# Hybrid layer: feed-forward, gated delta recurrence and softmax attention, feed-forward

A Trainium2 kernel in raw Bass, and a series of changes to it. Each change is traced through the code, then its result is given.

The kernel runs one layer of 512 tokens by 1024 channels: a feed-forward stage, a mixer that merges a gated delta recurrence with an ALiBi softmax attention, an output projection and a second feed-forward stage. The sync engine streams weight slabs through a ring of four slots, and the scalar and vector engines split each slab into a high and a low part. The tensor engine multiplies the parts into the eight PSUM banks, while the pool engine makes constants, squares and masked matrices. Each engine runs its own instruction stream, and named semaphores alone order producers and consumers across engines. Buffers share fixed SBUF offsets and PSUM banks, so the same counts also guard reuse.

## The inputs

The reference program's inputs, by name, type and shape:

~~~text
x: float32 [1, 512, 1024]
ffn1_pre_w: float32 [1, 1024]
ffn1_w_gate: float32 [1, 1024, 2816]
ffn1_w_up: float32 [1, 1024, 2816]
ffn1_w_down: float32 [1, 2816, 1024]
ffn1_post_w: float32 [1, 1024]
mix_pre_w: float32 [1, 1024]
w_in: float32 [1, 1024, 5640]
dn_conv_w: float32 [1, 4, 1536]
dn_a_log: float32 [1, 4]
dn_dt_bias: float32 [1, 4]
dn_norm_w: float32 [1, 128]
w_branch_dn: float32 [1, 512, 1024]
w_branch_mb: float32 [1, 512, 1024]
w_out: float32 [1, 1024, 1024]
mix_post_w: float32 [1, 1024]
ffn2_pre_w: float32 [1, 1024]
ffn2_w_gate: float32 [1, 1024, 2816]
ffn2_w_up: float32 [1, 1024, 2816]
ffn2_w_down: float32 [1, 2816, 1024]
ffn2_post_w: float32 [1, 1024]
~~~

## The kernel

This version passes the check below. Parts that the changes do not touch are left out, as marked.

~~~python
from contextlib import ExitStack
import concourse.bass as bass
from concourse import mybir
F32 = mybir.dt.float32
F32R = mybir.dt.float32r
ALU = mybir.AluOpType
ACT = mybir.ActivationFunctionType
AX = mybir.AxisListType
P = 128
T, D, FF = 512, 1024, 2816
NT, NK, NF = T // P, D // P, FF // P
H, HD = 4, 128
C = 64
MH, MD = 8, 64
EPS = 1e-6
DNW, MBW = H * HD, MH * MD
COL_Z = 3 * DNW
COL_BA = COL_Z + DNW
COL_MBQ = COL_BA + 2 * H
COL_MBV = COL_MBQ + 2 * MBW
COL_GDN = COL_MBV + MBW
COL_GMB = COL_GDN + D
RING = 4
AHEAD = 2
N_FFN = 3 * NF
S_QKV = N_FFN
S_SIDE = S_QKV + 12
S_GATE = S_SIDE + 16
S_BRANCH = S_GATE + 16
S_OUT = S_BRANCH + NK
S_FFN2 = S_OUT + NK
N_SLABS = S_FFN2 + N_FFN
SIDE = ([("qk", j, COL_MBQ + j * P) for j in range(4)] + [("z", j, COL_Z + j * P) for j in range(4)]
        + [("qk", j, COL_MBQ + j * P) for j in range(4, 8)] + [("v", j, COL_MBV + j * P) for j in range(4)])
N_UNITS = MH * NT
STEPS = [[] for _ in range(64)]
for _m in range(N_UNITS + 3):
    STEPS[6 + _m * (58 - 6) // (N_UNITS + 3)].append(_m)
SQUARES = {9: 0, 11: 1, 13: 2, 16: 3}
DN_CLOSE = {19 + t: t for t in range(4)}
MB_CLOSE = {29: (0, 1), 30: (2,), 31: (3,)}
BRANCH_BANKS = (6, 0)
ROW_BANKS = (5, 2, 4, 3)
LEVELS = 6
FINS = (0, NF, NF + NK)
KB = 1024
TURNED = [(i, hf) for hf in range(2) for i in range(2)] + [(i, hf) for i in (2, 3) for hf in range(2)]
SEMAPHORES = """slab_hi slab_lo slab_used const_in const_made ffn_silu ffn_act
split_hi split_lo y_ready y_square y_root y_inverse y_scaled x_done x_square x_root x_inverse h_done
h_turned hT_hi hT_lo wpost_in wpre_in wpre_first x_kept x_back ba_hi ba_lo ba_summed ba_kept ba_ready convw_ready convw_done
exp_b beta_sum beta_ready dt_added dt_neg dt_min exp_t ln_t relu_t g_sum g_ready a_exp a_neg sums_ready
gc_ready last_diff decay_tok beta_exp chunk_decay
conv_start conv_tap conv_done qkv_done sq_made sq_hi_made sq_lo_made sq_summed col_made qk_root qk_inverse qk_scale iv_split sel_made qk_rows qk_done
vT_ready v_done z_done mbqk_done mbvT_done mbv_turned mbv_done
gb_ready diff_made eg_made qdec_done neg_made pos_made decay_row decay_col kk_ready qk_ready amat_done
dec_masked attn_done kT_ready kbe_done kdec_done
level_made turned_0 x0_made xc_made y_mat q_ready q_copied dy_ready dx_ready x_mat x_blocks
wt_ready wt_done u_ready u_done
ws_ready vnew_done kv_ready s_done o_ready o_done o_square o_sum o_root o_inverse o_scaled
oT_ready o_gated oT_hi oT_lo
s_ready s_biased s_max p_done pT_ready pT_copied pv_ready p_inverse mb_done gate_kept
gate_dn gate_mb merge_dn merge_mb merge_done out_done""".split()
def hybrid_layer(nc, x_in, ffn, w_in, conv_w, a_log, dt_bias, dn_norm_w, w_dn, w_mb, w_out, norms, out):
    ctx = ExitStack()
    with ctx:
        sem = {n: ctx.enter_context(nc.semaphore(n)) for n in SEMAPHORES}
        raw_in = [ctx.enter_context(nc.semaphore(f"raw_in{i}")) for i in range(RING)]
        x_in_sem = [ctx.enter_context(nc.semaphore(f"x_in{i}")) for i in range(NT)]
        base = nc.sbuf_base + (-nc.sbuf_base) % 32
        def at(name, kb, shape, dt=F32):
            return nc.alloc_sbuf_tensor_at(name, shape, dt, offset=base + int(kb * KB))
# ... lines 72 to 96 left out
        x_rt = at("x_rt", 104.875, [P, 3, NT])
        x_iv = at("x_iv", 104.9375, [P, 3, NT])
        dtb = at("dtb", 105, [P, H])
        alog = at("alog", 105.03125, [P, H])
        nega = at("nega", 105.0625, [P, H])
        nega2 = at("nega2", 105.09375, [P, H])
        qscale = at("qscale", 105.125, [8, 1])
        sel = at("sel", 105.15625, [8, 8], F32R)
        wba_raw = at("wba_raw", 105.25, [P, NK, 8])
        one_col_r = at("one_col_r", 105.25, [P, 8, 8], F32R)
        wba_hi = at("wba_hi", 105.5, [P, NK, 8], F32R)
        wba_lo = at("wba_lo", 105.75, [P, NK, 8], F32R)
        small = at("small", 206, [P, 28, NT * H])
        a_hi = at("a_hi", 182, [P, RING, T], F32R)
        a_lo = at("a_lo", 190, [P, RING, T], F32R)
        x = at("x", 106, [P, NT, D])
        hnat = at("hnat", 122, [P, 2, D])
        junk = at("junk", 130, [P, D])
        fact = at("fact", 134, [P, NF * T])
# ... lines 116 to 120 left out
        attnT = at("attnT", 122, [P, NT, T])
        kdec = at("kdec", 130, [P, NT, T])
        qkT = at("qkT", 138, [P, 2 * H, T])
        v = at("v", 154, [P, NT, DNW])
        zT = at("zT", 162, [P, H, T])
        mbqk = at("mbqk", 170, [P, 8, T])
        mbv = at("mbv", 186, [P, NT, MBW])
        cacc = at("cacc", 194, [P, 2, T])
        sq = at("sq", 198, [P, 2, T])
        sq_lo = at("sq_lo", 198, [P, 2, T], F32R)
        sq_hi = at("sq_hi", 202, [P, 2, T], F32R)
        qk_rt = at("qk_rt", 84, [8, T])
        qk_iv = at("qk_iv", 86, [8, T])
        baT = at("baT", 86, [2 * H, T])
        iv_hi = at("iv_hi", 92, [8, T], F32R)
        iv_lo = at("iv_lo", 94, [8, T], F32R)
        vT = at("vT", 88, [P, 2, T])
        amat = at("amat", 194, [P, 2 * H, P])
        cmat = at("cmat", 198, [P, 2 * H, P])
        x_bd = at("x_bd", 84, [P, 2 * H, P])
# ... lines 141 to 157 left out
        x_keep = nc.dram_tensor("x_keep", (T, D), F32, kind="Internal").ap()
        ps = ctx.enter_context(nc.psum_tensor("ps", [P, 8, T], F32))
        (BETA0, BETA1, BETA, DTA, DTN, DTM, EXPT, LNT, RELU, GSUM, G, GC, LASTD, DECT, EGC, BEG,
         CD0, CD1, OSS, ORT, OIV) = range(21)
        PM, PS, PI = 21, 23, 25
        def row(r, n=1):
            return small[:, r:r + n, :].rearrange("p a b -> p (a b)")
        def row_th(r):
            return small[:, r, :].rearrange("p (t h) -> p t h", h=H)
        def heads(ap):
            return ap.rearrange("p (h d) -> p h d", h=H)
        def per_head(r, t, n=1):
            return small[:, r, t * H:(t + n) * H].unsqueeze(2).to_broadcast([P, n * H, HD])
        def over(ap, n):
            return ap.unsqueeze(1).to_broadcast([P, n, ap.shape[-1]])
        def banks(b, n=2):
            return ps[:, b:b + n, :].rearrange("p b (h d) -> p (b h) d", d=P)
        def ybank(i):
            return 2 * i
# ... lines 177 to 181 left out
        def slab(first, j, i=0):
            return first + j + 4 * i, (first + j) % RING, (first + j) // RING + i
        block = ctx.enter_context(nc.Block())
        @block.sync
        def _(sp):
            def load(number, slot, src, dst=None):
                if dst is None:
                    dst, src = (a.rearrange("p (h n) -> p h n", h=2) for a in (raw[:, slot, :], src))
                m = dst.shape[1] // 2
                for hf in range(2):
                    sp.dma_start(dst[:, hf * m:(hf + 1) * m, :], src[:, hf * m:(hf + 1) * m, :]).then_inc(raw_in[slot], 16)
# ... lines 193 to 199 left out
            def ffn_loads(f, s0):
                wg, wu, wd = ffn[f]
                def pair(i, first=False):
                    for j in range(4):
                        if first and 0 < j < 3:
                            load_x(j + 1)
                        s, slot, _ = slab(s0, j, i)
                        free(s, first)
                        load(s, slot, col_tile((wg, wu)[j % 2], (2 * i + j // 2) * P), k_view(slot))
                pair(0, f == 0)
                with sp.Fori(1, NF // 2) as i:
                    pair(i)
                def down(j, i=0):
                    s, slot, _ = slab(s0 + 2 * NF, j, i)
                    free(s)
                    load(s, slot, wd[bass.ds((j + 4 * i) * P, P), :])
                down(0)
                with sp.Fori(0, (NF - 2) // 4) as i:
                    for j in range(1, 5):
                        down(j, i)
                down(NF - 1)
            def load_x(i):
                sp.dma_start(x[:, i, :], x_in[i * P:(i + 1) * P, :]).then_inc(x_in_sem[i], 16)
            load_x(0)
            load_x(1)
# ... lines 225 to 234 left out
            for n in range(NK):
# ... lines 236 to 238 left out
                for b, w in enumerate((w_dn, w_mb)):
                    src = w[:, n * P:(n + 1) * P].rearrange("(k p) n -> p k n", p=P)
                    sp.dma_start(v2[:, b], src).then_inc(raw_in[slot], 16)
            for k in range(NK):
                s, slot, _ = slab(S_OUT, k)
                free(s)
                load(s, slot, w_out[k * P:(k + 1) * P, :])
            ffn_loads(1, S_FFN2)
            for i in range(NT):
                for q in range(2):
                    cs = slice(q * T, (q + 1) * T)
                    sp.wait_ge(sem["x_done"], 2 * NT + 2 * i + q + 1)
                    sp.dma_start(out[i * P:(i + 1) * P, cs], x[:, i, cs]).then_inc(sem["out_done"], 16)
            sp.wait_ge(sem["out_done"], 16 * 2 * NT)
        def split_hi(act, number, slot, use, first=False):
            act.wait_ge(raw_in[slot], 32 * (use + 1))
            if not first:
                act.wait_ge(sem["slab_used"], number - RING + 1)
            act.activation(w_hi[:, slot, :], raw[:, slot, :], ACT.Copy).then_inc(sem["slab_hi"], 1)
        def split_lo(dve, number, slot, use):
            dve.wait_ge(sem["slab_hi"], number + 1)
            dve.tensor_tensor(w_lo[:, slot, :], raw[:, slot, :], w_hi[:, slot, :].bitcast(F32),
                              ALU.subtract).then_inc(sem["slab_lo"], 1)
        @block.gpsimd
        def _(pool):
# ... lines 264 to 277 left out
            pool.dma_start(convw_rows[:], conv_w.rearrange("k (j p) -> (k j) p", p=P)).then_inc(sem["const_in"], 16)
            pool.dma_start(wpost[:], norms[0][1].partition_broadcast(P)).then_inc(sem["wpost_in"], 16)
            const(pool.tensor_tensor(ident_c[:], ident[:, 0:C], ident[:, C:P], ALU.add))
            const(pool.memset(upper[:], 1.0))
# ... lines 282 to 309 left out
            pool.wait_ge(sem["h_done"], NT)
            pool.dma_start(wpre[:], norms[1][0].partition_broadcast(P)).then_inc(sem["wpre_in"], 16)
            pool.wait_ge(sem["h_done"], 2 * NT)
            pool.dma_start(x_keep.rearrange("(t p) d -> p t d", p=P), x[:]).then_inc(sem["x_kept"], 16)
            for j in range(8):
                pool.wait_ge(sem["qkv_done"], j + 1)
                if j >= 2:
                    pool.wait_ge(sem["sq_summed"], j - 1)
                pool.tensor_tensor(sq[:, j % 2, :], qkT[:, j, :], qkT[:, j, :], ALU.mult).then_inc(sem["sq_made"], 1)
                pool.wait_ge(sem["sq_hi_made"], j + 1)
                pool.tensor_tensor(sq_lo[:, j % 2, :], sq[:, j % 2, :], sq_hi[:, j % 2, :].bitcast(F32),
                                   ALU.subtract).then_inc(sem["sq_lo_made"], 1)
            for pair in range(2):
                for l in range(LEVELS):
                    pool.wait_ge(sem["amat_done"], pair + 1)
                    if l == 1:
                        pool.wait_ge(sem["turned_0"], pair + 1)
                        pool.wait_ge(sem["x0_made"], pair + 1)
                    elif l > 1:
                        pool.wait_ge(sem["q_ready"], 5 * pair + l - 1)
                    pool.tensor_tensor(cmat[:], amat[:], over(level[:, l, :], 2 * H), ALU.mult).then_inc(sem["level_made"], 1)
            pool.wait_ge(sem["pv_ready"], MH)
            pool.dma_start(wpost[:], norms[1][1].partition_broadcast(P)).then_inc(sem["wpost_in"], 16)
            pool.wait_ge(sem["merge_done"], NK)
            pool.dma_start(wpre[:], norms[2][0].partition_broadcast(P)).then_inc(sem["wpre_in"], 16)
            pool.wait_ge(sem["x_kept"], 16)
            pool.wait_ge(sem["slab_used"], S_OUT)
            pool.dma_start(x[:], x_keep.rearrange("(t p) d -> p t d", p=P)).then_inc(sem["x_back"], 16)
            pool.wait_ge(sem["x_done"], 2 * NT)
            pool.dma_start(wpost[:], norms[2][1].partition_broadcast(P)).then_inc(sem["wpost_in"], 16)
        @block.scalar
        def _(act):
            A = act.activation
            ahead = [0]
            def hi_next(first=False):
                if ahead[0] < N_SLABS:
                    s, slot, use = slab(ahead[0], 0)
# ... lines 347 to 359 left out
            def pre(st, i):
                if st:
                    act.wait_ge(sem["x_done"], (st - 1) * NT + i + 1)
                    act.wait_ge(sem["y_square"], (st - 1) * NT + i + 1)
                else:
                    act.wait_ge(x_in_sem[i], 16)
                    if i == 0:
                        act.wait_ge(sem["const_made"], 2)
                if i:
                    act.wait_ge(sem["x_square"], st * NT + i)
                A(junk[:], x[:, i, :], ACT.Square, accum_out=x_ss[:, st, i:i + 1]).then_inc(sem["x_square"], 1)
                act.wait_ge(sem["x_square"], st * NT + i + 1)
                A(x_rt[:, st, i:i + 1], x_ss[:, st, i:i + 1], ACT.Sqrt, scale=1.0 / D, bias=eps1[:]).then_inc(sem["x_root"], 1)
# ... lines 373 to 397 left out
            def ffn_stage(f, s0):
                def tile(i, j):
                    if isinstance(i, int) and i == j == 0:
                        ahead[0] = s0 + RING
                    else:
                        for q in range(2):
                            split_hi(act, *slab(s0, AHEAD + 2 * j + q, i))
                    act.wait_ge(sem["slab_used"], s0 + 4 * i + 2 * j + 1)
                    if not (isinstance(i, int) and i == 0 and f == 0):
                        act.wait_ge(sem["ffn_act"], f * NF + 2 * i + j - 1)
                    A(silu[:, j, :], ps[:, 2 * j, :], ACT.Silu).then_inc(sem["ffn_silu"], 1)
                for j in range(2):
                    tile(0, j)
                with act.Fori(1, NF // 2 - 1) as i:
                    for j in range(2):
                        tile(i, j)
                if f == 0:
                    act.wait_ge(sem["const_in"], 16 * N_ROWS)
                    A(wba_hi[:], wba_raw[:], ACT.Copy).then_inc(sem["ba_hi"], 1)
                    A(sel[:], ident[0:8, 0:8], ACT.Copy).then_inc(sem["sel_made"], 1)
                    A(nega[:], alog[:], ACT.Exp).then_inc(sem["a_exp"], 1)
                tile(NF // 2 - 1, 0)
                act.wait_ge(sem["ffn_act"], f * NF + NF - 2)
                split_act(a_hi, fact[:, 0:T], 0)
                tile(NF // 2 - 1, 1)
                act.wait_ge(sem["ffn_act"], (f + 1) * NF)
                s1 = s0 + 2 * NF
                def step(j, i=0):
                    k = j + 4 * i
                    if not isinstance(k, int) or k + AHEAD < NF:
                        split_hi(act, *slab(s1, j + AHEAD, i))
                    act.wait_ge(sem["slab_used"], s1 + k - 2)
                    A(a_hi[:, (j + 1) % RING, :], fact[:, bass.ds((k + 1) * T, T)], ACT.Copy).then_inc(sem["split_hi"], 1)
                step(0)
                with act.Fori(0, (NF - 2) // 4 - 1) as i:
                    for j in range(1, 5):
                        step(j, i)
                for k in range(NF - 5, NF - 1):
                    step(k)
                ahead[0] = s1 + NF
# ... lines 438 to 443 left out
            def finish_qkv(j):
                act.wait_ge(sem["conv_done"], j + 1)
                if j >= 10:
                    act.wait_ge(sem["vT_ready"], j - 9)
                dst = qkT[:, j, :] if j < 8 else vT[:, j % 2, :]
                A(dst, cacc[:, j % 2, :], ACT.Silu).then_inc(sem["qkv_done"], 1)
            ab = ps[:, 4, 0:NT * 8].rearrange("p (t c) -> p t c", c=8)
            for j in range(12):
                if j >= 2:
                    hi_next()
                if j:
                    finish_qkv(j - 1)
                act.wait_ge(sem["slab_used"], S_QKV + j + 1)
                if j >= 2:
                    act.wait_ge(sem["qkv_done"], j - 1)
                A(cacc[:, j % 2, :], ps[:, j % 4, :], ACT.Copy, scale=convw[:, 3, j:j + 1]).then_inc(sem["conv_start"], 1)
                if 1 <= j <= 8:
                    act.wait_ge(sem["sq_made"], j)
                    A(sq_hi[:, (j - 1) % 2, :], sq[:, (j - 1) % 2, :], ACT.Copy).then_inc(sem["sq_hi_made"], 1)
                if j == 0:
                    act.wait_ge(sem["ba_lo"], 1)
                    A(one_col_r[:], one_col[:], ACT.Copy).then_inc(sem["col_made"], 1)
                if j == 3:
                    act.wait_ge(sem["ba_summed"], 1)
                    A(baT[:], ps[0:2 * H, 6, :], ACT.Copy).then_inc(sem["ba_kept"], 1)
                if j == 6:
                    act.wait_ge(sem["ba_ready"], 1)
                    A(row_th(BETA0), ab[:, :, 0:H], ACT.Exp, scale=-1.0).then_inc(sem["exp_b"], 1)
                if j == 7:
                    act.wait_ge(sem["dt_min"], 1)
                    A(row(EXPT), row(DTM), ACT.Exp).then_inc(sem["exp_t"], 1)
                    act.wait_ge(sem["exp_t"], 1)
                    A(row(LNT), row(EXPT), ACT.Ln, bias=1.0).then_inc(sem["ln_t"], 1)
                if j == 10:
                    act.wait_ge(sem["qk_scale"], 1)
                    A(iv_hi[:], qk_iv[:], ACT.Copy).then_inc(sem["iv_split"], 1)
                if j == 9:
                    act.wait_ge(sem["sq_summed"], 8)
                    A(qk_rt[:], ps[0:8, 5, :], ACT.Sqrt, bias=eps1[0:8, :]).then_inc(sem["qk_root"], 1)
            finish_qkv(11)
            act.wait_ge(sem["beta_ready"], 1)
            act.wait_ge(sem["gc_ready"], 1)
            A(row(EGC), row(GC), ACT.Exp).then_inc(sem["decay_tok"], 1)
# ... lines 487 to 489 left out
            def side_post(n):
# ... lines 491 to 493 left out
                if kind == "qk":
                    A(mbqk[:, j, :], y, ACT.Copy, scale=(float(MD) ** -0.5 if j < 4 else 1.0)).then_inc(sem["mbqk_done"], 1)
                elif kind == "z":
                    A(zT[:, j, :], y, ACT.Silu).then_inc(sem["z_done"], 1)
                else:
                    if j:
                        act.wait_ge(sem["mbv_turned"], j)
                    A(mbvT[:], y, ACT.Copy).then_inc(sem["mbvT_done"], 1)
            def side(f):
                if f % 2 == 0:
# ... lines 504 to 541 left out
            def units(g):
                for m in STEPS[g]:
                    if 2 <= m < N_UNITS + 2:
                        w = ((m - 2) % NT + 1) * P
                        act.wait_ge(sem["pT_ready"], m - 1)
                        A(probT[:, m % 2, 0:w], ps[:, 7, 0:w], ACT.Copy).then_inc(sem["pT_copied"], 1)
                    if m < N_UNITS:
                        w = (m % NT + 1) * P
                        act.wait_ge(sem["s_max"], m + 1)
                        A(logit[:, m % 3, 0:w], logit[:, m % 3, 0:w], ACT.Exp, bias=row(PM, 2)[:, m:m + 1],
                          accum_out=row(PS, 2)[:, m:m + 1]).then_inc(sem["p_done"], 1)
            for f in range(32):
# ... lines 554 to 580 left out
                for t in MB_CLOSE.get(f, ()):
                    act.wait_ge(sem["oT_ready"], NT + t + 1)
                    A(omb_hi[:, :, t * P:(t + 1) * P], ps[:, 2 + t, :].rearrange("p (k n) -> p k n", k=4),
                      ACT.Copy).then_inc(sem["oT_hi"], 1)
            gate_post(15)
            def split_merged(k):
# ... lines 587 to 605 left out
        def _(dve):
            ahead = [0]
            def lo_next():
                if ahead[0] < N_SLABS:
                    split_lo(dve, *slab(ahead[0], 0))
                    ahead[0] += 1
            def post(st, i):
                y = ps[:, ybank(i):ybank(i) + 2, :]
                dve.wait_ge(sem["y_root"], st * NT + i + 1)
                dve.reciprocal(y_iv[:, st, i:i + 1], y_rt[:, st, i:i + 1]).then_inc(sem["y_inverse"], 1)
                dve.wait_ge(sem["y_inverse"], st * NT + i + 1)
                dve.wait_ge(sem["wpost_in"], 16 * (st + 1))
                parts = 2 if st == 2 else 1
                if st or i:
                    dve.wait_ge(sem["x_done"], st * NT + parts * i)
                if i == 0 and st == 1:
                    dve.wait_ge(sem["x_back"], 16)
                w = D // parts
                for q in range(parts):
                    yq = y if parts == 1 else y[:, q:q + 1, :]
                    dve.scalar_tensor_tensor(scaled[:, q * w:(q + 1) * w].rearrange("p (a b) -> p a b", b=T), yq, y_iv[:, st, i:i + 1],
                                             wpost[:, q * w:(q + 1) * w].rearrange("p (a b) -> p a b", b=T), ALU.mult,
                                             ALU.mult).then_inc(sem["y_scaled"], 1)
                for q in range(parts):
                    dve.wait_ge(sem["y_scaled"], st * NT + parts * i + q + 1)
                    dve.tensor_tensor(x[:, i, q * w:(q + 1) * w], x[:, i, q * w:(q + 1) * w], scaled[:, q * w:(q + 1) * w],
                                      ALU.add).then_inc(sem["x_done"], 1)
            def pre(st, i):
                dve.wait_ge(sem["x_root"], st * NT + i + 1)
                dve.reciprocal(x_iv[:, st, i:i + 1], x_rt[:, st, i:i + 1]).then_inc(sem["x_inverse"], 1)
                dve.wait_ge(sem["x_inverse"], st * NT + i + 1)
                if i == 0:
                    if st:
                        dve.wait_ge(sem["wpre_in"], 16 * st)
                    else:
                        dve.wait_ge(sem["wpre_first"], 16)
                if i >= 2 or st:
                    dve.wait_ge(sem["h_turned"], 2 * (st * NT + i - 1))
                dve.scalar_tensor_tensor(hnat[:, i % 2, :], x[:, i, :], x_iv[:, st, i:i + 1], wpre[:],
                                         ALU.mult, ALU.mult).then_inc(sem["h_done"], 1)
            def turned(st, i, hf):
                dve.wait_ge(sem["hT_hi"], st * NT * 2 + TURNED.index((i, hf)) + 1)
                dst = (slice(None), slice(4 * hf, 4 * hf + 4), slice(i * P, (i + 1) * P))
                dve.tensor_tensor(hT_lo[dst], ps[:, ybank(i) + hf, :].rearrange("p (k n) -> p k n", k=4),
                                  hT_hi[dst].bitcast(F32), ALU.subtract).then_inc(sem["hT_lo"], 1)
            def boundary(post_st, pre_st):
                for i in range(NT):
# ... lines 653 to 715 left out
            ab = ps[:, 4, 0:NT * 8].rearrange("p (t c) -> p t c", c=8)
            def betas():
                dve.wait_ge(sem["exp_b"], 1)
                dve.tensor_tensor(row_th(DTA), ab[:, :, H:2 * H], dtb[:].unsqueeze(1).to_broadcast([P, NT, H]), ALU.add).then_inc(sem["dt_added"], 1)
                dve.tensor_scalar(row(BETA1), row(BETA0), 1.0, None, ALU.add).then_inc(sem["beta_sum"], 1)
                dve.wait_ge(sem["dt_added"], 1)
                dve.tensor_scalar(row(DTN), row(DTA), -1.0, None, ALU.mult).then_inc(sem["dt_neg"], 1)
                dve.wait_ge(sem["dt_neg"], 1)
                dve.tensor_tensor(row(DTM), row(DTA), row(DTN), ALU.min).then_inc(sem["dt_min"], 1)
                dve.wait_ge(sem["beta_sum"], 1)
                dve.reciprocal(row(BETA), row(BETA1)).then_inc(sem["beta_ready"], 1)
                dve.tensor_scalar(row(RELU), row(DTA), 0.0, None, ALU.max).then_inc(sem["relu_t"], 1)
                dve.wait_ge(sem["a_exp"], 1)
                dve.tensor_scalar(nega2[:], nega[:], -1.0, None, ALU.mult).then_inc(sem["a_neg"], 1)
            def decays():
                dve.wait_ge(sem["relu_t"], 1)
                dve.wait_ge(sem["ln_t"], 1)
                dve.tensor_tensor(row(GSUM), row(RELU), row(LNT), ALU.add).then_inc(sem["g_sum"], 1)
                dve.wait_ge(sem["g_sum"], 1)
                dve.wait_ge(sem["a_neg"], 1)
                dve.tensor_tensor(row_th(G), row_th(GSUM), nega2[:].unsqueeze(1).to_broadcast([P, NT, H]), ALU.mult).then_inc(sem["g_ready"], 1)
            for j in range(12):
                if j >= 2:
                    lo_next()
                if j == 10:
                    dve.wait_ge(sem["qk_root"], 1)
                    dve.reciprocal(qk_iv[:], qk_rt[:]).then_inc(sem["qk_inverse"], 1)
                    dve.wait_ge(sem["qk_inverse"], 1)
                    dve.tensor_scalar(qk_iv[:], qk_iv[:], qscale[:, 0:1], None, ALU.mult).then_inc(sem["qk_scale"], 1)
                dve.wait_ge(sem["conv_start"], j + 1)
                for k in range(1, 4):
                    acc = cacc[:, j % 2, k:T]
                    dve.scalar_tensor_tensor(acc, ps[:, j % 4, 0:T - k], convw[:, 3 - k, j:j + 1], acc, ALU.mult,
                                             ALU.add).then_inc(sem["conv_done" if k == 3 else "conv_tap"], 1)
                    if k < 3:
                        dve.wait_ge(sem["conv_tap"], 2 * j + k)
                if j == 6:
                    betas()
                if j == 7:
                    decays()
                if j == 10:
                    dve.wait_ge(sem["sums_ready"], 1)
                    dve.tensor_copy(row(GC), ps[:, 4, 64:80]).then_inc(sem["gc_ready"], 1)
                    dve.wait_ge(sem["gc_ready"], 1)
                    dve.tensor_tensor(row(LASTD), ps[:, 4, 80:96], row(GC), ALU.subtract).then_inc(sem["last_diff"], 1)
                if j == 11:
                    dve.wait_ge(sem["iv_split"], 1)
                    dve.tensor_tensor(iv_lo[:], qk_iv[:], iv_hi[:].bitcast(F32), ALU.subtract).then_inc(sem["iv_split"], 1)
                    v_heads(0)
                    v_heads(1)
# ... lines 766 to 773 left out
            def qk_norm(j):
                dve.wait_ge(sem["qk_rows"], j + 1)
                dve.tensor_tensor(qkT[:, j, :], qkT[:, j, :], ps[:, ROW_BANKS[j % 4], :], ALU.mult).then_inc(sem["qk_done"], 1)
            side(0)
            for j in range(4):
# ... lines 779 to 784 left out
            dve.wait_ge(sem["decay_tok"], 1)
            dve.tensor_tensor(row(BEG), row(EGC), row(BETA), ALU.mult).then_inc(sem["beta_exp"], 1)
            for pair in range(2):
                f = 2 + 15 * pair
# ... lines 789 to 873 left out
            def units(g):
                for m in STEPS[g]:
                    if m < N_UNITS:
                        h, i = divmod(m, NT)
                        w = (i + 1) * P
                        dve.wait_ge(sem["s_ready"], m + 1)
                        if m >= 3:
                            dve.wait_ge(sem["pT_ready"], m - 2)
                        slope = 2.0 ** (-8.0 * (h + 1) / MH)
                        dve.scalar_tensor_tensor(logit[:, m % 3, 0:w], alibi[:, T - w:T], slope, ps[:, 5, 0:w],
                                                 ALU.mult, ALU.add).then_inc(sem["s_biased"], 1)
                        dve.wait_ge(sem["s_biased"], m + 1)
                        dve.tensor_reduce(row(PM, 2)[:, m:m + 1], logit[:, m % 3, 0:w], AX.X, ALU.max, negate=True).then_inc(sem["s_max"], 1)
                    if m >= NT + 2 and m % NT == 2:
                        mb_out(m // NT - 1)
            for f in range(32):
# ... lines 890 to 896 left out
                if f < 16 and f % 2 == 0:
# ... lines 898 to 903 left out
                    else:
                        dve.wait_ge(sem["ws_ready"], c)
                        dve.tensor_tensor(vnew[r, :], v[r, t, :], ps[r, 2 + hf, :], ALU.subtract).then_inc(sem["vnew_done"], 1)
                elif f < 15:
                    dve.wait_ge(sem["kv_ready"], c + 1)
                    if c == 0:
                        dve.tensor_copy(state[:], ps[:, 4, :]).then_inc(sem["s_done"], 1)
                    else:
                        dve.wait_ge(sem["s_done"], c)
                        for h in range(H):
                            hs = slice(h * HD, (h + 1) * HD)
                            cd = row(CD0 + hf)[:, t * H + h:t * H + h + 1]
                            ins = dve.scalar_tensor_tensor(state[:, hs], state[:, hs], cd, ps[:, 4, hs], ALU.mult, ALU.add)
                        ins.then_inc(sem["s_done"], 1)
                units(2 * f + 1)
                if f in SQUARES:
                    t = SQUARES[f]
                    dve.wait_ge(sem["o_square"], t + 1)
                    dve.tensor_reduce(small[:, OSS, t * H:(t + 1) * H], heads(prod[:, t % 2, :]), AX.X, ALU.add).then_inc(sem["o_sum"], 1)
                if f == 18:
                    dve.wait_ge(sem["o_root"], 1)
                    dve.reciprocal(row(OIV), row(ORT)).then_inc(sem["o_inverse"], 1)
                    dve.wait_ge(sem["o_inverse"], 1)
                if 18 <= f < 18 + NT:
                    t = f - 18
                    dve.tensor_tensor(heads(v[:, t, :]), heads(v[:, t, :]), per_head(OIV, t), ALU.mult).then_inc(sem["o_scaled"], 1)
                if f in DN_CLOSE:
                    t = DN_CLOSE[f]
                    dve.wait_ge(sem["oT_ready"], t + 1)
                    dve.wait_ge(sem["z_done"], 4)
                    if t >= 2:
                        dve.wait_ge(sem["oT_lo"], t - 1)
                    else:
                        dve.wait_ge(sem["o_sum"], NT)
                    dve.scalar_tensor_tensor(heads(prod[:, t % 2, :]), heads(ps[:, 2 + t % 2, :]), normw[:, 0:1],
                                             zT[:, :, t * P:(t + 1) * P], ALU.mult, ALU.mult).then_inc(sem["o_gated"], 1)
                    dve.wait_ge(sem["oT_hi"], t + 1)
                    dve.tensor_tensor(odn_lo[:, :, t * P:(t + 1) * P], heads(prod[:, t % 2, :]),
                                      odn_hi[:, :, t * P:(t + 1) * P].bitcast(F32), ALU.subtract).then_inc(sem["oT_lo"], 1)
                for t in MB_CLOSE.get(f, ()):
                    dve.wait_ge(sem["oT_hi"], NT + t + 1)
                    dve.tensor_tensor(omb_lo[:, :, t * P:(t + 1) * P], heads(ps[:, 2 + t, :]),
                                      omb_hi[:, :, t * P:(t + 1) * P].bitcast(F32), ALU.subtract).then_inc(sem["oT_lo"], 1)
            def split_merged(k):
                split_act(m_hi, m_lo, merged[:, k * T:(k + 1) * T], FINS[1] + k + 1, k % RING)
            for n in range(NK):
# ... lines 950 to 953 left out
                if n:
                    dve.wait_ge(sem["merge_done"], n)
                dve.tensor_tensor(prod[:, 0, :], gates[2 * n][:], ps[:, b, :], ALU.mult).then_inc(sem["merge_dn"], 1)
                dve.wait_ge(sem["gate_mb"], n + 1)
                dve.tensor_tensor(prod[:, 1, :], gates[2 * n + 1][:], ps[:, b + 1, :], ALU.mult).then_inc(sem["merge_mb"], 1)
                dve.wait_ge(sem["merge_mb"], n + 1)
                dve.tensor_tensor(merged[:, n * T:(n + 1) * T], prod[:, 0, :], prod[:, 1, :], ALU.add).then_inc(sem["merge_done"], 1)
                if n >= 5:
                    split_merged(n - 5)
# ... lines 963 to 972 left out
        def _(pe):
            def products(out, pairs, first=True, last=True):
                n = len(pairs)
                for k, (s_hi, s_lo, m_hi, m_lo) in enumerate(pairs):
                    pe.matmul(out, s_hi, m_hi, start=first and k == 0, stop=False)
                    pe.matmul(out, s_hi, m_lo, start=False, stop=False)
                    mm = pe.matmul(out, s_lo, m_hi, start=False, stop=last and k == n - 1)
                return mm
            def kslice(slot, k):
                return w_hi[:, slot, k * P:(k + 1) * P], w_lo[:, slot, k * P:(k + 1) * P]
            def project(bank, slot):
                return products(ps[:, bank, :], [(*kslice(slot, k), hT_hi[:, k, :], hT_lo[:, k, :]) for k in range(NK)])
# ... lines 985 to 993 left out
            def opening(st, s0):
                for m in range(2):
                    cs = slice(m * 2 * P, (m + 1) * 2 * P)
                    for q in range(4):
                        s, slot, _ = slab(s0, q)
                        pe.wait_ge(sem["slab_lo"], s + 1)
                        for hf in range(2):
                            if q == 0:
                                pe.wait_ge(sem["hT_lo"], 2 * st * NT + (2 * (hf + 1) if m == 0 else 2 * NT))
                            mm = products(ps[:, q, cs], [(*kslice(slot, k), hT_hi[:, k, cs], hT_lo[:, k, cs])
                                                         for k in range(4 * hf, 4 * hf + 4)], hf == 0, hf == 1)
                        if m:
                            mm.then_inc(sem["slab_used"], 1)
                        elif q % 2 == 0:
                            turn(st, 2 + q // 2)
# ... lines 1009 to 1036 left out
            def ffn_stage(f, s0):
                def tile(i, j):
                    for q, name in enumerate(("ffn_silu", "ffn_act")):
                        s, slot, _ = slab(s0, 2 * j + q, i)
                        pe.wait_ge(sem["slab_lo"], s + 1)
                        pe.wait_ge(sem[name], f * NF + 2 * i + j - 1)
                        project(2 * j + q, slot).then_inc(sem["slab_used"], 1)
                with pe.Fori(1, NF // 2) as i:
                    for j in range(2):
                        tile(i, j)
                s1, n, a = s0 + 2 * NF, FINS[2 * f] + 1, (a_hi, a_lo)
                s, slot, _ = slab(s1, 0)
                pe.wait_ge(sem["split_lo"], n)
                pe.wait_ge(sem["slab_lo"], s + 1)
                if f == 0:
                    pe.wait_ge(sem["convw_done"], 1)
                for i in (2, 3, 0, 1):
                    if i < 2:
                        pe.wait_ge(sem["ffn_act"], (f + 1) * NF - 1 + i)
                    mm = tile_product(a, 0, slot, i, True, False)
                mm.then_inc(sem["slab_used"], 1)
                with pe.Fori(0, (NF - 5) // 4) as i:
                    for j in range(1, 5):
                        contract(a, *slab(s1, j, i)[:2], j % RING, n + j + 4 * i)
                for k in range((NF - 5) // 4 * 4 + 1, NF - 4):
                    contract(a, *slab(s1, k)[:2], k % RING, n + k)
                contract_last(a, s1, NF - 4, n + NF - 4, 1 if f == 0 else None)
            turn(0, 0)
            turn(0, 1)
            opening(0, 0)
            pe.wait_ge(sem["const_in"], 16 * N_ROWS)
            pe.transpose(ps[:, 7, 0:48], convw_rows[:], ident[0:48, 0:48]).then_inc(sem["convw_ready"], 1)
            ffn_stage(0, 0)
            def sum_squares(j):
                if j == 0:
                    pe.wait_ge(sem["col_made"], 1)
                pe.wait_ge(sem["sq_lo_made"], j + 1)
                pe.matmul(ps[0:8, 5, :], one_col_r[:, j, :], sq_hi[:, j % 2, :], start=j == 0, stop=False)
                pe.matmul(ps[0:8, 5, :], one_col_r[:, j, :], sq_lo[:, j % 2, :], start=False, stop=j == 7).then_inc(sem["sq_summed"], 1)
            def turn_v(h):
                pe.wait_ge(sem["qkv_done"], 8 + h + 1)
                if h >= 2:
                    pe.wait_ge(sem["v_done"], h - 1)
                for t in range(NT):
                    mm = pe.transpose(ps[:, 6 + h % 2, t * P:(t + 1) * P], vT[:, h % 2, t * P:(t + 1) * P], ident[:])
                mm.then_inc(sem["vT_ready"], 1)
            def half_slab(first, f, quarter=None):
                s, slot, _ = slab(first, f // 2)
                ks = range(4 * (f % 2), 4 * (f % 2) + 4)
                if quarter is not None:
                    ks = ks[2 * quarter:2 * quarter + 2]
                if ks[0] == 0:
                    pe.wait_ge(sem["slab_lo"], s + 1)
                mm = products(ps[:, f // 2 % 2, :], [(*kslice(slot, k), hT_hi[:, k, :], hT_lo[:, k, :]) for k in ks],
                              ks[0] == 0, ks[-1] == NK - 1)
                if ks[-1] == NK - 1:
                    mm.then_inc(sem["slab_used"], 1)
            opening(1, S_QKV)
            pe.wait_ge(sem["ba_lo"], 1)
            products(ps[0:2 * H, 6, :], [(wba_hi[:, k, :], wba_lo[:, k, :], hT_hi[:, k, :], hT_lo[:, k, :])
                                         for k in range(NK)]).then_inc(sem["ba_summed"], 1)
            for j in range(4, 12):
                s, slot, _ = slab(S_QKV, j)
                pe.wait_ge(sem["slab_lo"], s + 1)
                pe.wait_ge(sem["conv_done"], j - 3)
                project(j % 4, slot).then_inc(sem["slab_used"], 1)
                if j < 10:
                    for n in {4: (0, 1), 5: (2,), 6: (3, 4)}.get(j, (j - 2,)):
                        sum_squares(n)
                if j == 5:
                    pe.wait_ge(sem["ba_kept"], 1)
                    for t in range(NT):
                        mm = pe.transpose(ps[:, 4, t * 8:(t + 1) * 8], baT[:, t * P:(t + 1) * P], ident[0:8, 0:8])
                    mm.then_inc(sem["ba_ready"], 1)
                if j == 9:
                    pe.wait_ge(sem["const_made"], N_CONST)
                    pe.wait_ge(sem["g_ready"], 1)
                    for n, m in enumerate((upper[:], same[:], half[:, 0, :], half[:, 1, :])):
                        mm = pe.matmul(ps[:, 4, 64 + n * 16:80 + n * 16], m, row(G), start=True, stop=True)
                    mm.then_inc(sem["sums_ready"], 1)
                if j >= 10:
                    turn_v(j - 10)
            POSTED = {"qk": "mbqk_done", "z": "z_done", "v": "mbvT_done"}
            def side(f):
                n = f // 2
                if f % 2 == 0:
                    if n < 2:
                        pe.wait_ge(sem["conv_done"], 9 + n)
                    else:
                        kind, j, _ = SIDE[n - 2]
# ... lines 1127 to 1130 left out
            def turn_mbv(j):
# ... lines 1132 to 1138 left out
                mm.then_inc(sem["mbv_turned"], 1)
            def four(out_bank, lhsT, rhs, transpose=False):
                for h in range(H):
                    hs = slice(h * HD, (h + 1) * HD)
# ... lines 1143 to 1246 left out
            def units(g):
                for m in STEPS[g]:
                    if m == 0:
                        pe.wait_ge(sem["mbqk_done"], 8)
                        pe.wait_ge(sem["mbv_done"], 4)
                    if m < N_UNITS:
                        scores(m)
                    if m >= 3:
                        times_v(m - 3)
                    if 2 <= m < N_UNITS + 2:
                        turn_p(m - 2)
# ... lines 1258 to 1336 left out
N_ROWS = 5
N_CONST = 4 + 1 + 3 + 3 + 3 + 1 + 8 + 2 + 1 + 3 * LEVELS + 2
_INS = ["x", "ffn1_pre_w", "ffn1_w_gate", "ffn1_w_up", "ffn1_w_down", "ffn1_post_w", "mix_pre_w", "w_in",
# ... lines 1340 to 1348 left out
def kernel(**inputs):
# ... lines 1350 to 1355 left out
    for name in _INS:
        arr = _np.ascontiguousarray(inputs[name])
        arrays[f"in_{name}_dram"] = arr
        args[name] = nc.dram_tensor(f"in_{name}_dram", arr.shape, _mybir.dt.from_np(arr.dtype), kind="ExternalInput").ap()[0]
    out = nc.dram_tensor("out_0_dram", (1, T, D), F32, kind="ExternalOutput").ap()[0]
# ... lines 1361 to 1364 left out
~~~

## The check

Each version is built for the chip and then run in the instruction-level simulator with its race detector on. The run must end, and the outputs must be finite and agree with the reference within bounds. A version can fail by a data race (a PSUM bank conflict among them), a semaphore race, a deadlock, NaN or inf, wrong values, a read of memory that it has not written, or a refusal by the build. The simulator fills memory that was never written with NaN and refuses most reads of bytes that still belong to an earlier tile.

## Change 1, to the kernel above

This one passes the check and is taken as given; a later change starts from it.

~~~diff
--- before.py
+++ after.py
@@ -917,16 +917,16 @@
                         ins.then_inc(sem["s_done"], 1)
                 units(2 * f + 1)
                 if f in SQUARES:
-                    t = SQUARES[f]
-                    dve.wait_ge(sem["o_square"], t + 1)
-                    dve.tensor_reduce(small[:, OSS, t * H:(t + 1) * H], heads(prod[:, t % 2, :]), AX.X, ALU.add).then_inc(sem["o_sum"], 1)
+                    for t in (SQUARES[f],):
+                        dve.wait_ge(sem["o_square"], t + 1)
+                        dve.tensor_reduce(small[:, OSS, t * H:(t + 1) * H], heads(prod[:, t % 2, :]), AX.X, ALU.add).then_inc(sem["o_sum"], 1)
                 if f == 18:
                     dve.wait_ge(sem["o_root"], 1)
                     dve.reciprocal(row(OIV), row(ORT)).then_inc(sem["o_inverse"], 1)
                     dve.wait_ge(sem["o_inverse"], 1)
                 if 18 <= f < 18 + NT:
-                    t = f - 18
-                    dve.tensor_tensor(heads(v[:, t, :]), heads(v[:, t, :]), per_head(OIV, t), ALU.mult).then_inc(sem["o_scaled"], 1)
+                    for t in (f - 18,):
+                        dve.tensor_tensor(heads(v[:, t, :]), heads(v[:, t, :]), per_head(OIV, t), ALU.mult).then_inc(sem["o_scaled"], 1)
                 if f in DN_CLOSE:
                     t = DN_CLOSE[f]
                     dve.wait_ge(sem["oT_ready"], t + 1)
~~~

## Change 2, on top of change 1

~~~diff
--- before.py
+++ after.py
@@ -48,7 +48,7 @@
 SEMAPHORES = """slab_hi slab_lo slab_used const_in const_made ffn_silu ffn_act
 split_hi split_lo y_ready y_square y_root y_inverse y_scaled x_done x_square x_root x_inverse h_done
 h_turned hT_hi hT_lo wpost_in wpre_in wpre_first x_kept x_back ba_hi ba_lo ba_summed ba_kept ba_ready convw_ready convw_done
-exp_b beta_sum beta_ready dt_added dt_neg dt_min exp_t ln_t relu_t g_sum g_ready a_exp a_neg sums_ready
+exp_b exp_a beta_sum beta_ready dt_added dt_neg dt_min exp_t ln_t relu_t g_sum g_ready a_exp a_neg sums_ready
 gc_ready last_diff decay_tok beta_exp chunk_decay
 conv_start conv_tap conv_done qkv_done sq_made sq_hi_made sq_lo_made sq_summed col_made qk_root qk_inverse qk_scale iv_split sel_made qk_rows qk_done
 vT_ready v_done z_done mbqk_done mbvT_done mbv_turned mbv_done
@@ -245,11 +245,9 @@
                 load(s, slot, w_out[k * P:(k + 1) * P, :])
             ffn_loads(1, S_FFN2)
             for i in range(NT):
-                for q in range(2):
-                    cs = slice(q * T, (q + 1) * T)
-                    sp.wait_ge(sem["x_done"], 2 * NT + 2 * i + q + 1)
-                    sp.dma_start(out[i * P:(i + 1) * P, cs], x[:, i, cs]).then_inc(sem["out_done"], 16)
-            sp.wait_ge(sem["out_done"], 16 * 2 * NT)
+                sp.wait_ge(sem["x_done"], 2 * NT + i + 1)
+                sp.dma_start(out[i * P:(i + 1) * P, :], x[:, i, :]).then_inc(sem["out_done"], 16)
+            sp.wait_ge(sem["out_done"], 16 * NT)
         def split_hi(act, number, slot, use, first=False):
             act.wait_ge(raw_in[slot], 32 * (use + 1))
             if not first:
@@ -466,10 +464,10 @@
                 if j == 3:
                     act.wait_ge(sem["ba_summed"], 1)
                     A(baT[:], ps[0:2 * H, 6, :], ACT.Copy).then_inc(sem["ba_kept"], 1)
-                if j == 6:
+                if j == 5:
                     act.wait_ge(sem["ba_ready"], 1)
                     A(row_th(BETA0), ab[:, :, 0:H], ACT.Exp, scale=-1.0).then_inc(sem["exp_b"], 1)
-                if j == 7:
+                if j == 6:
                     act.wait_ge(sem["dt_min"], 1)
                     A(row(EXPT), row(DTM), ACT.Exp).then_inc(sem["exp_t"], 1)
                     act.wait_ge(sem["exp_t"], 1)
@@ -615,21 +613,14 @@
                 dve.reciprocal(y_iv[:, st, i:i + 1], y_rt[:, st, i:i + 1]).then_inc(sem["y_inverse"], 1)
                 dve.wait_ge(sem["y_inverse"], st * NT + i + 1)
                 dve.wait_ge(sem["wpost_in"], 16 * (st + 1))
-                parts = 2 if st == 2 else 1
                 if st or i:
-                    dve.wait_ge(sem["x_done"], st * NT + parts * i)
+                    dve.wait_ge(sem["x_done"], st * NT + i)
                 if i == 0 and st == 1:
                     dve.wait_ge(sem["x_back"], 16)
-                w = D // parts
-                for q in range(parts):
-                    yq = y if parts == 1 else y[:, q:q + 1, :]
-                    dve.scalar_tensor_tensor(scaled[:, q * w:(q + 1) * w].rearrange("p (a b) -> p a b", b=T), yq, y_iv[:, st, i:i + 1],
-                                             wpost[:, q * w:(q + 1) * w].rearrange("p (a b) -> p a b", b=T), ALU.mult,
-                                             ALU.mult).then_inc(sem["y_scaled"], 1)
-                for q in range(parts):
-                    dve.wait_ge(sem["y_scaled"], st * NT + parts * i + q + 1)
-                    dve.tensor_tensor(x[:, i, q * w:(q + 1) * w], x[:, i, q * w:(q + 1) * w], scaled[:, q * w:(q + 1) * w],
-                                      ALU.add).then_inc(sem["x_done"], 1)
+                dve.scalar_tensor_tensor(scaled[:].rearrange("p (a b) -> p a b", a=2), y, y_iv[:, st, i:i + 1],
+                                         wpost[:].rearrange("p (a b) -> p a b", a=2), ALU.mult, ALU.mult).then_inc(sem["y_scaled"], 1)
+                dve.wait_ge(sem["y_scaled"], st * NT + i + 1)
+                dve.tensor_tensor(x[:, i, :], x[:, i, :], scaled[:], ALU.add).then_inc(sem["x_done"], 1)
             def pre(st, i):
                 dve.wait_ge(sem["x_root"], st * NT + i + 1)
                 dve.reciprocal(x_iv[:, st, i:i + 1], x_rt[:, st, i:i + 1]).then_inc(sem["x_inverse"], 1)
@@ -749,11 +740,11 @@
                                              ALU.add).then_inc(sem["conv_done" if k == 3 else "conv_tap"], 1)
                     if k < 3:
                         dve.wait_ge(sem["conv_tap"], 2 * j + k)
+                if j == 5:
+                    betas()
                 if j == 6:
-                    betas()
-                if j == 7:
                     decays()
-                if j == 10:
+                if j == 9:
                     dve.wait_ge(sem["sums_ready"], 1)
                     dve.tensor_copy(row(GC), ps[:, 4, 64:80]).then_inc(sem["gc_ready"], 1)
                     dve.wait_ge(sem["gc_ready"], 1)
@@ -1101,14 +1092,14 @@
                 pe.wait_ge(sem["conv_done"], j - 3)
                 project(j % 4, slot).then_inc(sem["slab_used"], 1)
                 if j < 10:
-                    for n in {4: (0, 1), 5: (2,), 6: (3, 4)}.get(j, (j - 2,)):
+                    for n in {4: (0, 1), 5: (2, 3)}.get(j, (j - 2,)):
                         sum_squares(n)
-                if j == 5:
+                if j == 4:
                     pe.wait_ge(sem["ba_kept"], 1)
                     for t in range(NT):
                         mm = pe.transpose(ps[:, 4, t * 8:(t + 1) * 8], baT[:, t * P:(t + 1) * P], ident[0:8, 0:8])
                     mm.then_inc(sem["ba_ready"], 1)
-                if j == 9:
+                if j == 8:
                     pe.wait_ge(sem["const_made"], N_CONST)
                     pe.wait_ge(sem["g_ready"], 1)
                     for n, m in enumerate((upper[:], same[:], half[:, 0, :], half[:, 1, :])):
~~~

The change finishes and stores each final `x` tile whole, moves the beta, decay and `sums_ready` work one projection earlier, regroups `sum_squares`, and declares `exp_a`. Two things are to be checked: whether the waits among `ba_ready`, `dt_min`, `g_ready`, `sums_ready` and `sq_lo_made` can all be met in the new order, and whether every `x_done`, `y_scaled` and `out_done` threshold matches one increment per tile.

In the tensor loop, `sum_squares` runs 0 and 1 at `j == 4`, 2 and 3 at 5, then 4 to 7 at 6 to 9. Call 3 needs `sq_lo_made` 4, thus the scalar `sq_hi` copy at `j == 4`, which needs no projection past 4, and `sq_summed` 2 from tensor `j == 4`. `ba_ready` comes there too, after `ba_kept` from scalar `j == 3`, and scalar `j == 5` takes it. `betas()` at vector `j == 5` turns `exp_b` into `dt_min` for scalar `j == 6`, whose `ln_t` lets `decays()` raise `g_ready`. Tensor `j == 8` then raises `sums_ready` for vector `j == 9`. Every producer stands earlier in this chain, so no circle forms.

`post` adds one `y_scaled` and one `x_done` per tile. Three stages of `NT` = 4 give 12, and the stores wait for 9, 10, 11 and 12, each reached by that whole tile's add. Four stores add 16 each, the completion count in the Trainium skill's "DMA: Bandwidth & Descriptors", which meets `16 * NT` = 64.

Verdict: it passes the check.

Result: the version passed the check.

## Change 3, on top of change 2

~~~diff
--- before.py
+++ after.py
@@ -245,9 +245,11 @@
                 load(s, slot, w_out[k * P:(k + 1) * P, :])
             ffn_loads(1, S_FFN2)
             for i in range(NT):
-                sp.wait_ge(sem["x_done"], 2 * NT + i + 1)
-                sp.dma_start(out[i * P:(i + 1) * P, :], x[:, i, :]).then_inc(sem["out_done"], 16)
-            sp.wait_ge(sem["out_done"], 16 * NT)
+                for q in range(2):
+                    cs = slice(q * T, (q + 1) * T)
+                    sp.wait_ge(sem["x_done"], 2 * NT + 2 * i + q + 1)
+                    sp.dma_start(out[i * P:(i + 1) * P, cs], x[:, i, cs]).then_inc(sem["out_done"], 16)
+            sp.wait_ge(sem["out_done"], 16 * 2 * NT)
         def split_hi(act, number, slot, use, first=False):
             act.wait_ge(raw_in[slot], 32 * (use + 1))
             if not first:
~~~

The change makes the sync engine store each output tile as two column halves, each behind its own `x_done` wait, with the final `out_done` wait doubled. Two things are to be checked: whether the vector engine's `post` increments `x_done` often enough to meet every threshold up to `2 * NT + 2 * i + q + 1`, and whether each half of `x` is final when its store starts.

In the version it starts from, `post` finishes a tile with one `dve.tensor_tensor(x[:, i, :], x[:, i, :], scaled[:], ALU.add)`, which adds 1 to `x_done`. Stages `st` 0, 1 and 2 with `NT` = 4 tiles each make 12. The new thresholds `2 * NT + 2 * i + q + 1` are 9 and 10 for tile 0, 11 and 12 for tile 1, and 13 to 16 for tiles 2 and 3. Four stores go out. The fifth, with `i` = 2 and `q` = 0, asks for 13 after the vector engine has made its last add, so the sync engine parks there.

Each `post` after the first waits for `st * NT + i` of `x_done`, so a count of `2 * NT + i + 1` means that tile `i` is whole. The new threshold is never below that, because `2 * i + q` is at least `i`; every half that is stored is final.

The last wait asks `out_done` for 128, while four stores give 64. That is also out of reach, but it stands behind the fifth store's wait, and the sync engine never ends.

Verdict: it deadlocks.

Result: the version deadlocked.

~~~text
DeadlockException: Deadlock detected!
simulate(): machine quiescent with 5 timeline(s) still parked — deadlock:
  The program has branches, so an instruction said to be still to come may never run.
  Core 0: SP is stuck at I-627 (DMACopy, kernel.py:251): x_done (Sem114) is 12 and must be >= 13. Everything found on this core that adds to it has run; DVE I-3387 (TensorTensor, kernel.py:625) is the last in program order.
  Core 0: PL is stuck at I-7688 (EventSemaphore, just after kernel.py:339): barrier_Pool_Activation_PE_DVE_SP_gather (Sem96) is 3 and must be >= 4. SP I-7685 (Drain, just after kernel.py:251) would add 1, but comes 5 instructions after I-627, where SP is stuck.
[cut]
~~~

## Change 4, on top of change 2

~~~diff
--- before.py
+++ after.py
@@ -50,7 +50,7 @@
 h_turned hT_hi hT_lo wpost_in wpre_in wpre_first x_kept x_back ba_hi ba_lo ba_summed ba_kept ba_ready convw_ready convw_done
 exp_b exp_a beta_sum beta_ready dt_added dt_neg dt_min exp_t ln_t relu_t g_sum g_ready a_exp a_neg sums_ready
 gc_ready last_diff decay_tok beta_exp chunk_decay
-conv_start conv_tap conv_done qkv_done sq_made sq_hi_made sq_lo_made sq_summed col_made qk_root qk_inverse qk_scale iv_split sel_made qk_rows qk_done
+conv_start conv_tap conv_done qkv_done sq_made sq_summed qk_root qk_inverse qk_scale iv_split sel_made qk_rows qk_done
 vT_ready v_done z_done mbqk_done mbvT_done mbv_turned mbv_done
 gb_ready diff_made eg_made qdec_done neg_made pos_made decay_row decay_col kk_ready qk_ready amat_done
 dec_masked attn_done kT_ready kbe_done kdec_done
@@ -103,7 +103,6 @@
         qscale = at("qscale", 105.125, [8, 1])
         sel = at("sel", 105.15625, [8, 8], F32R)
         wba_raw = at("wba_raw", 105.25, [P, NK, 8])
-        one_col_r = at("one_col_r", 105.25, [P, 8, 8], F32R)
         wba_hi = at("wba_hi", 105.5, [P, NK, 8], F32R)
         wba_lo = at("wba_lo", 105.75, [P, NK, 8], F32R)
         small = at("small", 206, [P, 28, NT * H])
@@ -127,8 +126,6 @@
         mbv = at("mbv", 186, [P, NT, MBW])
         cacc = at("cacc", 194, [P, 2, T])
         sq = at("sq", 198, [P, 2, T])
-        sq_lo = at("sq_lo", 198, [P, 2, T], F32R)
-        sq_hi = at("sq_hi", 202, [P, 2, T], F32R)
         qk_rt = at("qk_rt", 84, [8, T])
         qk_iv = at("qk_iv", 86, [8, T])
         baT = at("baT", 86, [2 * H, T])
@@ -314,9 +311,6 @@
                 if j >= 2:
                     pool.wait_ge(sem["sq_summed"], j - 1)
                 pool.tensor_tensor(sq[:, j % 2, :], qkT[:, j, :], qkT[:, j, :], ALU.mult).then_inc(sem["sq_made"], 1)
-                pool.wait_ge(sem["sq_hi_made"], j + 1)
-                pool.tensor_tensor(sq_lo[:, j % 2, :], sq[:, j % 2, :], sq_hi[:, j % 2, :].bitcast(F32),
-                                   ALU.subtract).then_inc(sem["sq_lo_made"], 1)
             for pair in range(2):
                 for l in range(LEVELS):
                     pool.wait_ge(sem["amat_done"], pair + 1)
@@ -455,15 +449,9 @@
                 if j >= 2:
                     act.wait_ge(sem["qkv_done"], j - 1)
                 A(cacc[:, j % 2, :], ps[:, j % 4, :], ACT.Copy, scale=convw[:, 3, j:j + 1]).then_inc(sem["conv_start"], 1)
-                if 1 <= j <= 8:
-                    act.wait_ge(sem["sq_made"], j)
-                    A(sq_hi[:, (j - 1) % 2, :], sq[:, (j - 1) % 2, :], ACT.Copy).then_inc(sem["sq_hi_made"], 1)
-                if j == 0:
-                    act.wait_ge(sem["ba_lo"], 1)
-                    A(one_col_r[:], one_col[:], ACT.Copy).then_inc(sem["col_made"], 1)
                 if j == 3:
                     act.wait_ge(sem["ba_summed"], 1)
-                    A(baT[:], ps[0:2 * H, 6, :], ACT.Copy).then_inc(sem["ba_kept"], 1)
+                    A(baT[:], ps[0:2 * H, 5, :], ACT.Copy).then_inc(sem["ba_kept"], 1)
                 if j == 5:
                     act.wait_ge(sem["ba_ready"], 1)
                     A(row_th(BETA0), ab[:, :, 0:H], ACT.Exp, scale=-1.0).then_inc(sem["exp_b"], 1)
@@ -1059,11 +1047,8 @@
             pe.transpose(ps[:, 7, 0:48], convw_rows[:], ident[0:48, 0:48]).then_inc(sem["convw_ready"], 1)
             ffn_stage(0, 0)
             def sum_squares(j):
-                if j == 0:
-                    pe.wait_ge(sem["col_made"], 1)
-                pe.wait_ge(sem["sq_lo_made"], j + 1)
-                pe.matmul(ps[0:8, 5, :], one_col_r[:, j, :], sq_hi[:, j % 2, :], start=j == 0, stop=False)
-                pe.matmul(ps[0:8, 5, :], one_col_r[:, j, :], sq_lo[:, j % 2, :], start=False, stop=j == 7).then_inc(sem["sq_summed"], 1)
+                pe.wait_ge(sem["sq_made"], j + 1)
+                pe.matmul(ps[0:8, 5, :], one_col[:, j, :], sq[:, j % 2, :], start=j == 0, stop=j == 7).then_inc(sem["sq_summed"], 1)
             def turn_v(h):
                 pe.wait_ge(sem["qkv_done"], 8 + h + 1)
                 if h >= 2:
@@ -1084,22 +1069,19 @@
                     mm.then_inc(sem["slab_used"], 1)
             opening(1, S_QKV)
             pe.wait_ge(sem["ba_lo"], 1)
-            products(ps[0:2 * H, 6, :], [(wba_hi[:, k, :], wba_lo[:, k, :], hT_hi[:, k, :], hT_lo[:, k, :])
+            products(ps[0:2 * H, 5, :], [(wba_hi[:, k, :], wba_lo[:, k, :], hT_hi[:, k, :], hT_lo[:, k, :])
                                          for k in range(NK)]).then_inc(sem["ba_summed"], 1)
             for j in range(4, 12):
                 s, slot, _ = slab(S_QKV, j)
                 pe.wait_ge(sem["slab_lo"], s + 1)
                 pe.wait_ge(sem["conv_done"], j - 3)
                 project(j % 4, slot).then_inc(sem["slab_used"], 1)
-                if j < 10:
-                    for n in {4: (0, 1), 5: (2, 3)}.get(j, (j - 2,)):
-                        sum_squares(n)
                 if j == 4:
                     pe.wait_ge(sem["ba_kept"], 1)
                     for t in range(NT):
                         mm = pe.transpose(ps[:, 4, t * 8:(t + 1) * 8], baT[:, t * P:(t + 1) * P], ident[0:8, 0:8])
                     mm.then_inc(sem["ba_ready"], 1)
-                if j == 8:
+                if j == 9:
                     pe.wait_ge(sem["const_made"], N_CONST)
                     pe.wait_ge(sem["g_ready"], 1)
                     for n, m in enumerate((upper[:], same[:], half[:, 0, :], half[:, 1, :])):
~~~

The change squares in plain F32 without the hi/lo split, moves the `ba_summed` product to bank 5, drops the loop's `sum_squares` calls, and moves the `sums_ready` matmuls to `j == 9`. Two things are to be checked: whether bank 5 is free for the `baT` product and read before any reuse, and whether `sq_summed` reaches the counts that the pool and `qk_root` await.

`opening(1, S_QKV)` starts its second half behind `hT_lo` 16, and the vector subtractions in `turned` that raise it read banks `ybank(i) + hf`, bank 5 included. Those reads are over when the product enters `ps[0:2 * H, 5, :]`. The scalar engine copies it to `baT` at `j == 3` behind `ba_summed`. Before its `ba_kept` wait at `j == 4`, the tensor engine's only further product goes to bank 0, so bank 5 is free and read in time.

`sq_summed` is raised in `sum_squares`, whose loop calls the diff removes, so it stays 0. The pool makes two squares and parks at `j = 2` waiting for 1. The scalar engine has lost its `sq_made` wait and runs on to `j == 9`, where `act.wait_ge(sem["sq_summed"], 8)` holds it. `finish_qkv(9)` belongs to its pass 10, so `qkv_done` stays at 9, and the tensor engine's `turn_v(1)` at `j == 11` parks waiting for 10.

Bank 5 would also give `qk_rt` the `baT` product instead of sums, but that read stands behind the unmet wait.

Verdict: it deadlocks.

Result: the version deadlocked.

~~~text
DeadlockException: Deadlock detected!
simulate(): machine quiescent with 26 timeline(s) still parked — deadlock:
  core 0 I-1184: parked on SemWait { wait: SyncWait { sync_type: semaphore, id: 159, ant_name: Some("sq_summed"), wait_mode: sem_ge_imm, wait_value: Some(8), wait_reg: None }, receive_overhead_ns: 8 }
  core 0 I-1186: parked on DeviceAcquire { device: Engine { engine: Activation, component: WAIT_STAGE }, role: OTHER, parts: DeviceParts { mask: 65535, mode: 0 } }
  core 0 I-2370: parked on SemWait { wait: SyncWait { sync_type: semaphore, id: 100, ant_name: Some("slab_hi"), wait_mode: sem_ge_imm, wait_value: Some(79), wait_reg: None }, receive_overhead_ns: 7 }
  core 0 I-2372: parked on DeviceAcquire { device: Engine { engine: DVE, component: WAIT_STAGE }, role: OTHER, parts: DeviceParts { mask: 65535, mode: 0 } }
[cut]
~~~
